# A change to a kernel

A Trainium2 kernel in Tile. Each change is traced through the code before it is run; then its result is given, and at the end why.

## The inputs

From the reference program:

~~~python
D_MODEL = 1024
BATCH = 1
SEQ = 1024
DEPTH = 1
MIX_WIDTH = D_MODEL
POOL_WIDTH = MIX_WIDTH // 2
POOL_WINDOWS = (2, 4, 8, 16)
N_POOL_GROUPS = len(POOL_WINDOWS)
POOL_GROUP = POOL_WIDTH // N_POOL_GROUPS
NA_WIDTH = MIX_WIDTH - POOL_WIDTH
NA_HEAD_DIM = 64
NA_HEADS = NA_WIDTH // NA_HEAD_DIM
GRID_W = 64
WIN_ROWS = 8
WIN_COLS = 16
COL_BLOCK = 16
COL_BAND = 2 * WIN_COLS
N_COL_BLOCKS = GRID_W // COL_BLOCK
D_FF = 4 * D_MODEL
IN_WIDTH = POOL_WIDTH + 3 * NA_WIDTH
EPS = 1e-6
kernel_name = "hybrid_pool_neighbourhood_attn_block"
_drawn_inputs = setup_inputs
def setup_inputs(seed: int = 0) -> dict:
    key = jax.random.key(seed)
    ks = jax.random.split(key, 12)
    f32 = jnp.float32
    x = jax.random.normal(ks[0], (BATCH, SEQ, D_MODEL), f32)
    norm_mix_g = 1.0 + 0.02 * jax.random.normal(ks[1], (DEPTH, D_MODEL), f32)
    w_in = jax.random.normal(ks[2], (DEPTH, D_MODEL, IN_WIDTH), f32) * D_MODEL ** -0.5
    w_pool = jax.random.normal(ks[3], (DEPTH, N_POOL_GROUPS, POOL_GROUP, POOL_GROUP), f32) * POOL_GROUP ** -0.5
    pool_scale = 1.0 + 0.1 * jax.random.normal(ks[4], (DEPTH, POOL_WIDTH), f32)
    rpb = 0.5 * jax.random.normal(ks[5], (DEPTH, NA_HEADS, 2 * WIN_ROWS - 1, 2 * WIN_COLS - 1), f32)
    w_out = jax.random.normal(ks[6], (DEPTH, MIX_WIDTH, D_MODEL), f32) * MIX_WIDTH ** -0.5
    norm_mlp_g = 1.0 + 0.02 * jax.random.normal(ks[7], (DEPTH, D_MODEL), f32)
    w_up = jax.random.normal(ks[8], (DEPTH, D_MODEL, D_FF), f32) * D_MODEL ** -0.5
    w_down = jax.random.normal(ks[9], (DEPTH, D_FF, D_MODEL), f32) * D_FF ** -0.5
    final_g = 1.0 + 0.02 * jax.random.normal(ks[10], (D_MODEL,), f32)
    return {"x": x, "norm_mix_g": norm_mix_g, "w_in": w_in, "w_pool": w_pool,
            "pool_scale": pool_scale, "rpb": rpb, "w_out": w_out,
            "norm_mlp_g": norm_mlp_g, "w_up": w_up, "w_down": w_down,
            "final_g": final_g}
def setup_inputs(seed=0):
    import zlib
    import numpy as np
    out = dict(_drawn_inputs(seed))
    spreads = {}
    factors = {'norm_mix_g': 4.407, 'norm_mlp_g': 3.445, 'final_g': 2.916}
    for name, (base, spread) in spreads.items():
        noise = np.random.default_rng([zlib.crc32(name.encode()), seed]).standard_normal(out[name].shape)
        drawn = base * np.exp(spread * noise) if base else spread * noise
        out[name] = __import__('jax').numpy.asarray(drawn.astype(out[name].dtype))
    for name, factor in factors.items():
        out[name] = (out[name] * factor).astype(out[name].dtype)
    return out
~~~

## The kernel

This version passes the check below. Parts that the changes do not touch are left out, as marked.

~~~python
from contextlib import ExitStack
import concourse.bass as bass
import concourse.tile as tile
from concourse import mybir
from concourse.masks import make_identity
from concourse._compat import with_exitstack
F32 = mybir.dt.float32
F32R = mybir.dt.float32r
AF = mybir.ActivationFunctionType
ALU = mybir.AluOpType
PSUM = bass.MemoryType.PSUM
DRAM = bass.MemoryType.DRAM
P = 128
T = 1024
D = 1024
DFF = 4096
NC8 = 8
HALF = 512
WINDOWS = (2, 4, 8, 16)
GW = 64
EPS = 1e-6
BIG = 1e30
BANDS = ((0, 24, 0), (8, 32, 1), (24, 32, 1), (40, 24, 2))
WIDTHS = (24, 32, 24)
WOFF = (0, 24, 56)
# ... lines 26 to 32 stand in the diff
    nc = tc.nc
    x = x[0]
    w_in = w_in[0]
    w_pool = w_pool[0]
    rpb = rpb[0]
    w_out = w_out[0]
    w_up = w_up[0]
    w_down = w_down[0]
    out = out[0]
    const = ctx.enter_context(tc.tile_pool(name="const", bufs=1))
# ... lines 43 to 62 stand in the diff
    make_identity(nc, ident)
    mhalf = const.tile([P, 1], F32, name="mhalf")
    nc.gpsimd.memset(mhalf, -0.5)
    psc = const.tile([P, 4], F32, name="psc")
    ef = const.tile([P, 4, 16], F32, name="ef")
    for g, w in enumerate(WINDOWS):
# ... lines 69 to 72 left out
    def split(hi, lo, src, lo_eng=None):
        nc.scalar.copy(out=hi, in_=src)
        (lo_eng or nc.vector).tensor_tensor(out=lo, in0=src, in1=r32(hi), op=ALU.subtract)
    def rstd(ssq):
        ms = small.tile([P, 1], F32, tag="ms", name="ms")
        if len(ssq) == 2:
            nc.gpsimd.tensor_scalar(out=ms, in0=ssq[0], scalar1=ssq[1], scalar2=EPS,
                                    op0=ALU.add, op1=ALU.add)
        else:
            nc.gpsimd.tensor_scalar(out=ms, in0=ssq[0], scalar1=EPS, scalar2=None, op0=ALU.add)
# ... lines 83 to 85 left out
    def sumsq(src, scratch):
        ssq = small.tile([P, 1], F32, tag="ssq", name="ssq")
        nc.scalar.activation(out=scratch, in_=src, func=AF.Square, scale=D ** -0.5, accum_out=ssq)
        return ssq
    def normed(src, gs, hn):
        n = D // len(gs)
        cuts = [slice(k * n, (k + 1) * n) for k in range(len(gs))]
        rs = rstd([sumsq(src[:, c], hn[:, c]) for c in cuts])
        for c, g in zip(cuts, gs):
            nc.vector.scalar_tensor_tensor(out=hn[:, c], in0=src[:, c], scalar=rs, in1=g,
                                           op0=ALU.mult, op1=ALU.mult)
    def transposed(hn, hi, lo, t0, tags):
        for g in range(2):
            pt = bank(tags[g])
# ... lines 100 to 102 left out
            split(hi[g][:, :, t0:t0 + P], lo[g][:, :, t0:t0 + P],
                  pt.rearrange("p (k t) -> p k t", k=4))
    def three(ps, wh, wl, ah, al, first, last, more=False):
        nc.tensor.matmul(ps, wh, ah, start=first, stop=False, skip_group_check=more)
        yield
        nc.tensor.matmul(ps, wh, al, start=False, stop=False, skip_group_check=more)
        yield
        nc.tensor.matmul(ps, wl, ah, start=False, stop=last, skip_group_check=more)
        yield
    later = []
    def step(k):
        if later and k % 4 == 0:
            later.pop(0)()
    def flush():
        while later:
            later.pop(0)()
    def run(steps):
        for k, _ in enumerate(steps):
            step(k)
    def quads(ts):
        return [t.rearrange("p (c t) -> p c t", c=4) for t in ts]
    vd = dram.tile([T, HALF], F32, name="vd")
    ad = dram.tile([T, D], F32, name="ad")
    di = dram.tile([8, 5, 16, KR, WSUM], F32, name="di")
    df = dram.tile([8, 8, 16, 8, WSUM], F32, name="df")
    x2 = dram.tile([T, D], F32, name="x2")
    us = [dram.tile([NPAIR, P, HALF], F32, name=f"us{i}") for i in range(7)]
    def pieces(hi, lo, src, n, eng=None):
        w = src.shape[1] // n
        for k in range(n):
            sl = slice(k * w, (k + 1) * w)
            later.append(lambda sl=sl: split(hi[:, sl], lo[:, sl], src[:, sl], lo_eng=eng))
    def fetch(col):
        raw = t4("wraw").rearrange("p (c n) -> p c n", c=NC8)
        nc.sync.dma_start(out=raw, in_=w_in[:, col:col + P].rearrange("(c p) n -> p c n", p=P))
# ... lines 138 to 145 stand in the diff
        wvh = vp.tile([P, NC8, HALF], F32R, name="wvh")
        wvl = vp.tile([P, NC8, HALF], F32R, name="wvl")
        gb = vp.tile([P, D], F32, name="gb")
        ones = vp.tile([1, P], F32, name="ones")
        grow = vp.tile([1, D], F32, name="grow")
        xts, raws = [], []
        def load_x(tt, parts=1):
            xt = t4("xt")
            n = D // parts
            for k in range(parts):
                nc.sync.dma_start(out=xt[:, k * n:(k + 1) * n],
                                  in_=x[tt * P:(tt + 1) * P, k * n:(k + 1) * n])
            xts.append(xt)
        tb = pv.enter_context(tc.tile_pool(name="tb", bufs=1))
        p0 = tb.tile([8, 15, 72], F32, name="p0")
        strip = tb.tile([P, 15, 32], F32, name="strip")
        nc.gpsimd.memset(ones, 1.0)
        nc.vector.memset(p0, 0.0)
# ... lines 164 to 170 stand in the diff
            if i == 1:
                load_x(1)
        nc.sync.dma_start(out=p0[:, :, 32:63], in_=rpb)
        with nc.allow_non_contiguous_dma(reason="512 scales"):
            nc.sync.dma_start(out=psc, in_=pool_scale.rearrange("o (g p) -> p (o g)", p=P))
        for tt in range(2, NC8):
            load_x(tt)
        gps = [bank("O") for _ in range(2)]
        for nh, ps in enumerate(gps):
            nc.tensor.matmul(ps, ones, grow[:, nh * HALF:(nh + 1) * HALF], start=True, stop=True)
        def norm_x(tt):
            hn = hp_.tile([P, D], F32, tag="hn", name="hn")
            normed(xts[tt], gps if tt == 0 else [gb], hn)
            return hn
        def project_v(tt):
            tsl = slice(tt * P, (tt + 1) * P)
            ps = bank("pp")
            for c in range(NC8):
                g, k = divmod(c, 4)
                run(three(ps, hh[g][:, k, tsl], hl[g][:, k, tsl], wvh[:, c, :], wvl[:, c, :],
                          c == 0, c == NC8 - 1))
            vs = t2("vs")
            nc.scalar.copy(out=vs, in_=ps)
            nc.sync.dma_start(out=vd[tsl, :], in_=vs)
        transposed(norm_x(0), hh, hl, 0, ("S", "T"))
        for nh, ps in enumerate(gps):
            nc.scalar.copy(out=gb[:, nh * HALF:(nh + 1) * HALF], in_=ps)
        nc.vector.tensor_scalar(out=p0, in0=p0, scalar1=-1.0, scalar2=None, op0=ALU.mult)
        for b in range(16):
            nc.sync.dma_start(out=strip[8 * b:8 * b + 8], in_=p0[:, :, 39 - b:71 - b])
        for c in range(NC8):
            split(wvh[:, c, :], wvl[:, c, :], raws[c // 2][:, c % 2, :])
# ... lines 203 to 248 left out
        hn = norm_x(1)
        for tt in range(NC8):
            if tt + 1 < NC8:
                transposed(hn, hh, hl, (tt + 1) * P, ("S", "T"))
            if tt + 2 < NC8:
                hn = norm_x(tt + 2)
# ... lines 255 to 257 left out
            if tt == 3:
                weights.append(fetch(cols.pop(0)))
# ... lines 260 to 264 left out
    def project(w, pss, chunks=range(NC8), blocked=False):
        for th, ps in pss:
            sl = slice(th * HALF, (th + 1) * HALF)
            for c in chunks:
                g, k = divmod(c, 4)
                ah, al = hh[g][:, k, sl], hl[g][:, k, sl]
# ... lines 271 to 273 left out
                yield from three(ps, w[0][:, c, :], w[1][:, c, :], ah, al, c == 0, c == NC8 - 1)
    mixed = {}
    def pool_group(g, loaded):
        w = WINDOWS[g]
        wgt = loaded()
        u = t4w("u")
        nc.gpsimd.memset(u[:, 0:8], 0.0)
        nc.gpsimd.memset(u[:, 1032:1040], 0.0)
        for th in range(2):
            ps = bank("pp")
            yield from project(wgt, [(th, ps)])
            nc.scalar.copy(out=u[:, 8 + th * HALF:8 + (th + 1) * HALF], in_=ps)
        wg = k2.tile([P, 512], F32, tag="k2", name="wr")[:, :P]
# ... lines 287 to 297 stand in the diff
            s = sums[-1]
            nl, nr = w // 2, w // 2 - 1
            nc.vector.tensor_tensor(out=s[:, 8:8 + nl], in0=s[:, 8:8 + nl], in1=ef[:, g, 0:nl], op=ALU.mult)
            if nr:
                nc.vector.tensor_tensor(out=s[:, 1032 - nr:1032], in0=s[:, 1032 - nr:1032],
                                        in1=ef[:, g, 8:8 + nr], op=ALU.mult)
            nc.vector.scalar_tensor_tensor(out=u[:, 8:1032], in0=s[:, 8:1032], scalar=1.0 / w,
                                           in1=u[:, 8:1032], op0=ALU.mult, op1=ALU.subtract)
        def weights_split():
            split(wgs[:, :P], wgs[:, P:2 * P], wg)
        def parts(k):
            if k == 0:
                plh.append(t4("plh", F32R))
                pll.append(t4("pll", F32R))
            sl = slice(k * HALF, (k + 1) * HALF)
            split(plh[0][:, sl], pll[0][:, sl], u[:, 8 + k * HALF:8 + (k + 1) * HALF])
        chain = [first]
        k, lo, hi = 1, 1, 1040
        while 2 * k < w:
            lo, hi = lo + k, hi - k
            chain.append(lambda k=k, lo=lo, hi=hi: double(k, lo, hi))
            k *= 2
        later.extend(chain + [mean, weights_split, lambda: parts(0), lambda: parts(1)])
        def last():
            mixed[g] = t4("mx")
            for th in range(2):
                sl = slice(th * HALF, (th + 1) * HALF)
                ps = bank("pp")
                yield from three(ps, wgs[:, :P], wgs[:, P:2 * P], plh[0][:, sl], pll[0][:, sl], True, True)
                nc.scalar.activation(out=mixed[g][:, sl], in_=ps, func=AF.Copy, scale=psc[:, g:g + 1])
        return last
    with ExitStack() as pt_:
        bp = pt_.enter_context(tc.tile_pool(name="bp", bufs=1))
        qk = pt_.enter_context(tc.tile_pool(name="qk", bufs=12))
        sp = pt_.enter_context(tc.tile_pool(name="sp", bufs=4))
# ... lines 333 to 346 left out
        def load_v(hp, j):
            c0, w, _ = BANDS[j]
            raw = t2("vraw").rearrange("p (c n) -> p c n", c=4)
            for c in range(4):
                src = bass.AP(vd.tensor, vd.offset + (c * 4 * GW + c0) * HALF + hp * P,
# ... lines 352 to 360 left out
        def tq(name):
            return qk.tile([P, T], F32R, tag="qk", name=name)
        def side(e):
            return slice(64 * e, 64 * e + 64), slice(64 - 64 * e, 128 - 64 * e)
        ready = {}
        def project_qk(hp, loaded, last_first=False):
# ... lines 367 to 382 left out
            def evac(th, ps):
                sl = slice(th * HALF, (th + 1) * HALF)
# ... lines 385 to 403 left out
        tiles = [(hp, j, e, rb) for hp in range(4) for j in range(4) for e in range(2) for rb in range(2)]
        bs, vraw, vhls, state = [], {}, {}, {}
# ... lines 406 to 427 left out
        def softmax(i, s, mn):
# ... lines 429 to 434 left out
            nc.gpsimd.tensor_scalar(out=s[:, :n], in0=s[:, :n], scalar1=ri,
                                    scalar2=1.0, op0=ALU.mult, op1=ALU.mult)
        def turned(i, s):
            w = BANDS[tiles[i][1]][1]
            pt = bank("T")
            for c in range(3):
                nc.tensor.transpose(pt[:4 * w, c * P:(c + 1) * P], s[:, c * 4 * w:(c + 1) * 4 * w], ident)
            pth = sp.tile([P, 3, 2, P], F32R, tag="pth", name="pth", bufs=2)
            split(pth[:4 * w, :, 0, :], pth[:4 * w, :, 1, :],
                  pt[:4 * w, :3 * P].rearrange("p (c q) -> p c q", c=3))
            return pth
        def values(i, pth):
            hp, j, e, rb = tiles[i]
            w = BANDS[j][1]
            if rb == 0:
                state["po"] = bank("O")
# ... lines 451 to 456 left out
        def gathered(i, po):
# ... lines 458 to 460 left out
            me, ot = side(e)
            pov = po.rearrange("p (r l q) -> p r l q", r=2, l=2)
            o1 = sp.tile([P, 2, P], F32, tag="o1", name="o1", bufs=2)
            nc.scalar.copy(out=o1[me], in_=pov[ot, :, 0, :])
            nc.vector.tensor_tensor(out=o1[me], in0=pov[me, :, 0, :], in1=o1[me], op=ALU.add)
            bv = bs[hp].rearrange("p (r c) -> p r c", c=GW)[me, :, 16 * j:16 * j + 16]
            nc.vector.tensor_tensor(
# ... lines 468 to 474 stand in the diff
            raw = t4("woraw")
            nc.sync.dma_start(out=raw, in_=w_out[i * HALF + c * P:i * HALF + (c + 1) * P, :])
            cs = slice(c * D, (c + 1) * D)
            pieces(wos[i][0][:, cs], wos[i][1][:, cs], raw, 2, nc.gpsimd if c % 2 else None)
        def out_half(ms, wo, tt, nh, ps):
            tl = slice((tt % 4) * P, (tt % 4 + 1) * P)
            for c in range(4):
# ... lines 482 to 495 stand in the diff
                        wo_chunk(1, tt // 2)
                    xt = t4("xt")
                    nc.sync.dma_start(out=xt, in_=x[tt * P:(tt + 1) * P, :])
                    for nh in range(2):
                        nsl = slice(nh * HALF, (nh + 1) * HALF)
                        ps = bank("pp")
                        yield from out_half(ma[th], wos[0], tt, nh, ps)
# ... lines 503 to 511 stand in the diff
            finish = None
            for o in order[1:]:
                if isinstance(o, str):
                    steps = project_qk(int(o[1]), loaded, o == "q3")
                else:
                    steps = pool_group(o, loaded)
                if finish:
                    for _ in range(40):
                        next(steps)
                        yield
                    flush()
# ... lines 523 to 529 stand in the diff
                    flush()
                    wo_half(0)
                finish = yield from steps
            flush()
            yield from out_pools()
# ... lines 535 to 537 left out
        run(project_qk(0, loaded))
# ... lines 539 to 541 left out
        fill = enumerate(filler())
        state["done"] = 0
        def pump(upto):
            while state["done"] < upto:
                k = next(fill, None)
                if k is None:
                    return
                state["done"] += 1
                step(k[0])
        soft, turn = {}, {}
        for i in range(len(tiles) + 3):
            if i < len(tiles):
                hp, j, e, rb = tiles[i]
                if (j, e, rb) == (0, 0, 0):
                    bs.append(t4("bt"))
                soft[i], mn = scores(i)
            if i - 2 in soft:
                turn[i - 2] = turned(i - 2, soft.pop(i - 2))
# ... lines 560 to 568 left out
            pump(at + 5)
            po = values(i - 3, turn.pop(i - 3)) if i - 3 in turn else None
            pump(at + 11)
            if po is not None:
                gathered(i - 3, po)
# ... lines 574 to 652 stand in the diff
        px[b], pe[b] = bank("pp"), bank("O")
# ... lines 654 to 665 stand in the diff
        nc.sync.dma_start(out=raws[b], in_=w_up[:, 2 * b * P:2 * (b + 1) * P]
# ... lines 667 to 680 stand in the diff
        a11, a12 = raw[:, 0:4, 0:P], raw[:, 4:8, 0:P]
        a21, a22 = raw[:, 0:4, P:2 * P], raw[:, 4:8, P:2 * P]
        src = {1: a11, 2: a12, 3: a12, 4: a22, 7: a21}.get(i)
        if i == 5:
            src = temps[b] = sp_.tile([P, 4, P], F32, tag="t", name="t", bufs=2)
            nc.vector.tensor_tensor(out=src, in0=a21, in1=a22, op=ALU.add)
        elif i == 6:
            src = temps[b]
            nc.vector.tensor_tensor(out=src, in0=src, in1=a11, op=ALU.subtract)
        elif i == 7:
            nc.vector.tensor_tensor(out=src, in0=a11, in1=src, op=ALU.subtract)
        elif i == 3:
            nc.vector.tensor_tensor(out=src, in0=src, in1=temps.pop(b), op=ALU.subtract)
        s = sp_.tile([P, 2, 4, P], F32R, tag="s", name="s")
        split(s[:, 0], s[:, 1], src)
        cuts[b, i] = s
        if i == 4 and b + 3 < NPAIR:
# ... lines 698 to 723 stand in the diff
        return c
    def stored(i, b, src):
        nc.sync.dma_start(out=us[i - 1][b], in_=src)
    def relu2(ps, other, sub=False):
        r = tu("r")
        if sub:
            nc.vector.tensor_tensor(out=r, in0=other, in1=ps, op=ALU.subtract)
        else:
            nc.vector.tensor_tensor(out=r, in0=ps, in1=other, op=ALU.add)
# ... lines 733 to 735 left out
    lazy = []
    def u_sums(b):
        sums = {}
        def one(i, x, y, op):
            def go():
                z = r12[b] if i == 7 else tu("s")
                sums[i] = z
                nc.vector.tensor_tensor(out=z, in0=x(), in1=y(), op=op)
                stored(i, b, z)
            lazy.append(go)
        one(5, lambda: r12[b], lambda: r22[b], ALU.add)
        one(6, lambda: sums[5], lambda: r11[b], ALU.subtract)
        one(7, lambda: r11[b], lambda: r12[b], ALU.subtract)
        one(3, lambda: r21[b], lambda: sums[6], ALU.subtract)
    def multiply(b, i):
        s = cuts.pop((b, i))
        if i == 1:
            px[b] = bank("pp")
            product(px[b], s, ops[1])
        elif i == 5:
            pw[b] = bank("S")
            product(pw[b], s, ops[5])
        elif i == 6:
            product(px[b], s, ops[6], True)
        elif i == 2:
            pe[b] = bank("O")
            product(pe[b], s, ops[2])
        elif i == 7:
            product(px[b], s, ops[7], True)
        elif i == 3:
            product(pw[b], s, ops[3], True)
        else:
            pz[b] = bank("T")
            product(pz[b], s, ops[4])
    def evacuate(b, i):
        if i == 1:
            m1[b] = copied(px[b], "m1")
        elif i == 5:
            m5[b] = copied(pw[b], "m5")
        elif i == 6:
            m16[b] = copied(px[b], "m16")
        elif i == 2:
            r11[b] = relu2(pe[b], m1[b])
            stored(1, b, r11[b])
        elif i == 7:
            m167[b] = copied(px[b], "m167")
            r22[b] = relu2(px[b], m5[b])
            stored(4, b, r22[b])
        elif i == 3:
            r12[b] = relu2(pw[b], m16[b])
        else:
# ... lines 787 to 826 stand in the diff
        6: ((1, 1, qr), qp, (qp, qr, qp)),
        3: (None, qr, None),
        7: (None, qq, (qq, qr, qq)),
        2: ((1, 0, qr), qr, None),
        4: (None, qp, (qp, qp, qr)),
    }
    order_d = [(i, b) for i in plan for b in range(NPAIR)]
    loaded_u, cut_d = {}, {}
# ... lines 835 to 863 stand in the diff
    def save(ps, name):
        out = kept(name)
        for tt in range(4):
            nc.scalar.copy(out=out[tt], in_=ps[tt])
        return out
# ... lines 869 to 893 stand in the diff
                c[1] = save(pa, "m1")
            elif i == 5:
                c[5] = save(pb, "m5")
            elif i == 6:
                c[16] = save(pa, "m16")
# ... lines 899 to 904 left out
                added(c[1], pb)
        elif b == 2:
            if i == 5:
                residual(c[1], 0, 0)
            elif i == 6:
# ... lines 910 to 926 stand in the diff
            load_d(*order_d[n + LOADS])
        if n + CUTS < len(order_d):
            cut_pair(*order_d[n + CUTS])
        if b == 0:
            if i in (1, 4):
                pa = [bank(t) for t in TAGS]
            elif i in (5, 2):
                pb = [bank(t) for t in TAGS]
        ps = pa if i in (1, 6, 7, 4) else pb
        more = i in (6, 3, 7)
        if i == 4 and b >= NPAIR - STAGGERED:
            held[b] = cut_d.pop((i, b))
            continue
        s, t = cut_d.pop((i, b))
        for tt in range(4):
            four(s, t, tt, ps, b == 0, b == NPAIR - 1, more)
        after(i, b)
    for tt in range(4):
        for b, (s, t) in held.items():
# ... lines 946 to 954 stand in the diff
        nc.scalar.dma_start(out=out[rows, HALF:], in_=y[:, HALF:])
        nc.vector.tensor_scalar(out=y[:, :HALF], in0=z, scalar1=rs, scalar2=None, op0=ALU.mult)
        nc.sync.dma_start(out=out[rows, :HALF], in_=y[:, :HALF])
_INS = ['x', 'norm_mix_g', 'w_in', 'w_pool', 'pool_scale', 'rpb', 'w_out',
        'norm_mlp_g', 'w_up', 'w_down', 'final_g']
_OUTS = [((1, 1024, 1024), 'float32')]
def kernel(**inputs):
# ... lines 962 to 968 left out
    for name in _INS:
        a = _np.ascontiguousarray(inputs[name])
        arrays[f"in_{name}_dram"] = a
        args.append(nc.dram_tensor(f"in_{name}_dram", a.shape, _mybir.dt.from_np(a.dtype), kind="ExternalInput").ap())
    for i, (shape, dtype) in enumerate(_OUTS):
        dt = _mybir.dt.from_np(_np.dtype(dtype))
        args.append(nc.dram_tensor(f"out_{i}_dram", shape, dt, kind="ExternalOutput").ap())
# ... lines 976 to 979 left out
~~~

## The check

Each version is built for the chip and then run in the instruction-level simulator with its race detector on. The run must end, and the outputs must be finite and agree with the reference within bounds. A version can fail by a data race, a semaphore race, a deadlock, NaN or inf, wrong values, a read of memory that it has not written, or a refusal by the build. The simulator fills memory that was never written with NaN and refuses most reads of bytes that still belong to an earlier tile. Tile gives a tile its slot at its first write; tiles of one tag take their slots in the order in which the code first writes them, while other ready work may be reordered; a deadlock over slots is found when the kernel is built. The race detector takes semaphore waits and drains, with what follows from them, as order. Queue order serves between TensorE's matmuls and transposes, except in the row-tile case below; on another engine it does not order a compute instruction's write after an earlier compute instruction's read, whatever the distance. It also counts as data races, when nothing orders them, two engines on one PSUM bank and 32-partition quadrant, reads included; two matmuls from different row tiles of one tiling mode into one bank and quadrant; and two Pool instructions in which different Q7 cores both read or both write the same 16 partitions, the cores being counted from each operand's start partition. A wait on an engine's compute instruction covers its earlier compute instructions. Most reads of SBUF or PSUM bytes last written under another tensor's name are refused, padding included.

## Change 1, to the kernel above

~~~diff
--- before.py
+++ after.py
@@ -26,7 +26,10 @@
 WSUM = 80
 KR = 12
 NPAIR = 16
+NARROW, WIDE = 12, 4
+PAD = 72
 EARLY = 2
+LOADS, CUTS, STAGGERED = 10, 4, 4
 @with_exitstack
 def block_kernel(ctx, tc, x, norm_mix_g, w_in, w_pool, pool_scale, rpb, w_out,
                  norm_mlp_g, w_up, w_down, final_g, out):
@@ -43,20 +46,39 @@
     dram = ctx.enter_context(tc.tile_pool(name="dram", bufs=1, space=DRAM))
     psum = ctx.enter_context(tc.tile_pool(name="psum", bufs=2, space=PSUM))
     small = ctx.enter_context(tc.tile_pool(name="small", bufs=4))
+    pad = ctx.enter_context(tc.tile_pool(name="pad", bufs=1))
+    pad.tile([P, PAD], F32, name="padding")
+    ka = ctx.enter_context(tc.tile_pool(name="ka", bufs=2, side="right", reuse_waits="tile"))
+    k2 = ctx.enter_context(tc.tile_pool(name="k2", bufs=4, side="right"))
     first = ExitStack()
-    k2 = first.enter_context(tc.tile_pool(name="k2", bufs=4, side="right"))
-    k4 = first.enter_context(tc.tile_pool(name="k4", bufs=16, side="right"))
-    k16 = first.enter_context(tc.tile_pool(name="k16", bufs=4, side="right"))
+    kb = first.enter_context(tc.tile_pool(name="kb", bufs=2, side="right"))
+    k4 = first.enter_context(tc.tile_pool(name="k4", bufs=1, side="right"))
     def bank(tag):
         return psum.tile([P, 512], F32, tag=tag, name=f"ps_{tag}")
     def t2(name, dt=F32):
         return k2.tile([P, 512], dt, tag="k2", name=name)
+    turn4 = [0, 0, 0]
+    slot_of, free4 = {}, []
+    def at4(i, name, dt=F32, n=1024):
+        t = k4.tile([P, n if i < NARROW else 1152], dt, tag=f"k4_{i}", name=name)
+        t = t if i < NARROW else t[:, :n]
+        slot_of[id(t)] = i, t
+        return t
     def t4(name, dt=F32):
-        return k4.tile([P, 1024], dt, tag="k4", name=name)
-    def t4w(name):
-        return k4.tile([P, 1040], F32, tag="k4", name=name)
-    def t16(name):
-        return k16.tile([P, 4096], F32R, tag="k16", name=name)
+        i = turn4[0] % NARROW
+        turn4[0] += 1
+        return at4(i, name, dt)
+    def t4w(name, k=1):
+        i = NARROW + 2 * (k - 1) + turn4[k] % 2
+        turn4[k] += 1
+        return at4(i, name, n=1040)
+    def take4(name, dt=F32):
+        return at4(free4.pop(0), name, dt)
+    def give4(*ts):
+        for t in ts:
+            free4.append(slot_of[id(t)][0])
+    def t16(pool, name):
+        return pool.tile([P, 4096], F32R, tag="k16", name=name)
     def r32(ap):
         return ap.bitcast(F32)
     ident = const.tile([P, P], F32, name="ident")
@@ -138,8 +160,7 @@
         wh = t4("wh", F32R).rearrange("p (c n) -> p c n", c=NC8)
         wl = t4("wl", F32R).rearrange("p (c n) -> p c n", c=NC8)
         return wh, wl, raw
-    hh = quads([t16("hh0"), t16("hh1")])
-    hl = quads([t16("hl0"), t16("hl1")])
+    hh, hl = zip(*[quads([t16(k, "hh"), t16(k, "hl")]) for k in (ka, kb)])
     with ExitStack() as pv:
         vp = pv.enter_context(tc.tile_pool(name="vp", bufs=1))
         hp_ = pv.enter_context(tc.tile_pool(name="hn", bufs=2))
@@ -164,7 +185,7 @@
         nc.scalar.dma_start(out=grow, in_=norm_mix_g)
         load_x(0, 2)
         for i in range(4):
-            raw = t4("wvraw").rearrange("p (c n) -> p c n", c=2)
+            raw = at4(NARROW + i, "wvraw").rearrange("p (c n) -> p c n", c=2)
             nc.sync.dma_start(out=raw, in_=w_in[2 * i * P:2 * (i + 1) * P, 1536:2048]
                               .rearrange("(c p) n -> p c n", p=P))
             raws.append(raw)
@@ -287,11 +308,11 @@
         nc.sync.dma_start(out=wg, in_=w_pool[g])
         wgs = k2.tile([P, 512], F32R, tag="k2", name="wgs")
         plh, pll = [], []
-        sums = [u, t4w("ps0")]
+        sums = [u, t4w("ps0", 2)]
         def first():
             nc.vector.tensor_tensor(out=sums[1][:, 1:1040], in0=u[:, 0:1039], in1=u[:, 1:1040], op=ALU.add)
         def double(k, lo, hi):
-            s, d = sums[-1], t4w("ps1")
+            s, d = sums[-1], t4w("ps1", 2)
             nc.vector.tensor_tensor(out=d[:, lo:hi], in0=s[:, lo - k:hi - k], in1=s[:, lo + k:hi + k], op=ALU.add)
             sums.append(d)
         def mean():
@@ -468,7 +489,7 @@
                 out=bv, in0=pov[me, :, 1, :].rearrange("p r (a b) -> p r a b", b=16),
                 in1=o1[me].rearrange("p r (a b) -> p (r a) b", b=16), op=ALU.add)
         def wo_half(i):
-            wos[i] = t16("woh"), t16("wol")
+            wos[i] = t16(ka, "woh"), t16(ka, "wol")
             for c in range(4):
                 wo_chunk(i, c)
         def wo_chunk(i, c):
@@ -482,14 +503,18 @@
                 sl = slice(c * D + nh * HALF, c * D + (nh + 1) * HALF)
                 yield from three(ps, ms[c][:, 0, tl], ms[c][:, 1, tl], wo[0][:, sl], wo[1][:, sl],
                                  c == 0, c == 3)
-        def m_split(src, th, pool, tag, eng=None):
-            m = pool.tile([P, 1024], F32R, tag=tag, name="msp").rearrange("p (l t) -> p l t", l=2)
-            split(m[:, 0, :], m[:, 1, :], src[:, th * HALF:(th + 1) * HALF], lo_eng=eng)
+        def m_split(src, th, t):
+            m = t.rearrange("p (l t) -> p l t", l=2)
+            split(m[:, 0, :], m[:, 1, :], src[:, th * HALF:(th + 1) * HALF])
             return m
+        mts = []
+        def m_attn(h, th, t):
+            mts.append(t)
+            mb[th].append(m_split(bs[h], th, t))
         wos = {}
         ma, mb = [[], []], [[], []]
         def out_pools():
-            wos[1] = t16("woh"), t16("wol")
+            wos[1] = t16(kb, "woh"), t16(kb, "wol")
             for th in range(2):
                 for tt in range(4 * th, 4 * th + 4):
                     if tt % 2 == 0:
@@ -503,9 +528,9 @@
                         nc.vector.tensor_tensor(out=xt[:, nsl], in0=ps, in1=xt[:, nsl], op=ALU.add)
                     nc.sync.dma_start(out=ad[tt * P:(tt + 1) * P, :], in_=xt)
                     if th == 0:
-                        later.append(lambda g=tt: ma[1].append(m_split(mixed[g], 1, qk, "qk")))
+                        later.append(lambda g=tt: ma[1].append(m_split(mixed[g], 1, tq("msp"))))
                     elif tt < 7:
-                        later.append(lambda h=tt - 4: mb[0].append(m_split(bs[h], 0, k4, "k4")))
+                        later.append(lambda h=tt - 4: m_attn(h, 0, t4("msp", F32R)))
                 if th == 0:
                     flush()
         def filler():
@@ -523,7 +548,7 @@
                     yield from finish()
                     finish = None
                 if o == "q3":
-                    later.extend(lambda g=g: ma[0].append(m_split(mixed[g], 0, k4, "k4")) for g in range(4))
+                    later.extend(lambda g=g: ma[0].append(m_split(mixed[g], 0, t4("msp", F32R))) for g in range(4))
                     for _ in range(32):
                         next(steps)
                         yield
@@ -574,79 +599,106 @@
         for _, k in fill:
             step(0)
         flush()
-        mb[0].append(m_split(bs[3], 0, k4, "k4"))
-    hbs = ExitStack()
-    hb = hbs.enter_context(tc.tile_pool(name="hb", bufs=3, reuse_waits="tile"))
-    ue = hbs.enter_context(tc.tile_pool(name="ue", bufs=EARLY, reuse_waits="tile"))
-    hrs = ExitStack()
-    hrp = hrs.enter_context(tc.tile_pool(name="hr", bufs=4, reuse_waits="tile"))
+        m_attn(3, 0, t4("msp", F32R))
+    hb = ctx.enter_context(tc.tile_pool(name="hb", bufs=5, reuse_waits="tile"))
     def t_op(pool):
-        return pool.tile([P, 2, 4, HALF], F32R, tag="h", name="hop")
-    ops = {i: t_op(hb) for i in (1, 2, 5)}
-    b11r, b21r, t2r, b22r = [hrp.tile([P, 4, HALF], F32, tag="hr", name="hr") for _ in range(4)]
+        return pool.tile([P, 2, 4, HALF], F32R, tag="h" if pool is hb else "k16", name="hop")
+    ops = {i: t_op(hb) for i in (1, 5, 2, 3, 4)}
+    ops.update({i: t_op(ka) for i in (6, 7)})
+    live = {slot_of[id(t)][0] for t in mts + bs}
+    free4.extend(i for i in [(turn4[0] + k) % NARROW for k in range(NARROW)] + [*range(NARROW, NARROW + WIDE)]
+                 if i not in live)
     def load_early(b):
-        raw = t4("uraw").rearrange("p (c n) -> p c n", c=NC8)
+        t = take4("uraw")
+        raw = t.rearrange("p (c n) -> p c n", c=NC8)
         nc.sync.dma_start(out=raw, in_=w_up[:, 2 * b * P:(2 * b + 1) * P]
                           .rearrange("(c p) n -> p c n", p=P))
+        return t, raw
+    def split_early(t, raw):
         out = []
         for k in range(2):
-            s = t4("us", F32R).rearrange("p (l c n) -> p l c n", l=2, c=4)
+            s = take4("us", F32R).rearrange("p (l c n) -> p l c n", l=2, c=4)
             split(s[:, 0], s[:, 1], raw[:, 4 * k:4 * k + 4, :])
             out.append(s)
+        give4(t)
         return out
     def product(ps, s, t, more=False):
         for c in range(4):
             run(three(ps, s[:, 0, c], s[:, 1, c], t[:, 0, c], t[:, 1, c], c == 0 and not more, c == 3, more))
-    def h2t(hn, tt):
+    def op_split(i, tsl, src):
+        split(ops[i][:, 0, :, tsl], ops[i][:, 1, :, tsl], src)
+    halves = {}
+    def h2t(hn, tt, parts=(0, 1)):
         th, t0 = divmod(tt, 4)
         tsl = slice(t0 * P, (t0 + 1) * P)
-        pts = []
-        for g in range(2):
-            pt = bank("ST"[g])
-            for k in range(4):
-                c = 4 * g + k
-                nc.tensor.transpose(pt[:, k * P:(k + 1) * P], hn[:, c * P:(c + 1) * P], ident)
-            pts.append(pt.rearrange("p (k t) -> p k t", k=4))
-        if th == 0:
-            for pv, raw, o in zip(pts, (b11r, b21r), (ops[1], ops[2])):
-                nc.scalar.copy(out=raw[:, :, tsl], in_=pv)
-                split(o[:, 0, :, tsl], o[:, 1, :, tsl], raw[:, :, tsl])
-        else:
-            t1 = t2("t1").rearrange("p (k t) -> p k t", k=4)
-            nc.vector.tensor_tensor(out=t1, in0=pts[0], in1=b11r[:, :, tsl], op=ALU.subtract)
-            nc.vector.tensor_tensor(out=t2r[:, :, tsl], in0=pts[1], in1=t1, op=ALU.subtract)
-            nc.scalar.copy(out=b22r[:, :, tsl], in_=pts[1])
-            split(ops[5][:, 0, :, tsl], ops[5][:, 1, :, tsl], t1)
-    gb2 = t4("gb2")
+        if 0 in parts:
+            pts = []
+            for g in range(2):
+                pt = bank("ST"[g])
+                for k in range(4):
+                    c = 4 * g + k
+                    nc.tensor.transpose(pt[:, k * P:(k + 1) * P], hn[:, c * P:(c + 1) * P], ident)
+                pts.append(pt.rearrange("p (k t) -> p k t", k=4))
+            if th == 0:
+                halves[t0] = []
+                for i, pv in zip((1, 2), pts):
+                    b = t2("b").rearrange("p (k t) -> p k t", k=4)
+                    nc.scalar.copy(out=b, in_=pv)
+                    op_split(i, tsl, b)
+                    halves[t0].append(b)
+                return
+            tt1, tt2 = [t2("t").rearrange("p (k t) -> p k t", k=4) for _ in range(2)]
+            nc.vector.tensor_tensor(out=tt1, in0=pts[0], in1=halves[t0][0], op=ALU.subtract)
+            op_split(5, tsl, tt1)
+            nc.vector.tensor_tensor(out=tt2, in0=pts[1], in1=tt1, op=ALU.subtract)
+            op_split(6, tsl, tt2)
+            halves[t0] += [tt2, pts[1]]
+        if 1 in parts and th == 1:
+            b11, b21, tt2, b22 = halves.pop(t0)
+            nc.vector.tensor_tensor(out=b11, in0=tt2, in1=b11, op=ALU.subtract)
+            op_split(7, tsl, b11)
+            op_split(3, tsl, b22)
+            nc.vector.tensor_tensor(out=b21, in0=tt2, in1=b21, op=ALU.subtract)
+            op_split(4, tsl, b21)
+    gb2 = take4("gb2")
     nc.sync.dma_start(out=gb2, in_=norm_mlp_g[0].partition_broadcast(P))
-    acc = []
-    hn = None
-    early = []
-    def load_acc(tt):
-        a = t4("acc")
-        nc.sync.dma_start(out=a, in_=ad[tt * P:(tt + 1) * P, :])
-        acc.append(a)
+    acc = {}
+    before = None
+    raw_early, early = [], []
+    tiles_o = [0, 4, 1, 5, 2, 3, 6, 7]
+    def load_acc(k):
+        if k < NC8:
+            tt = tiles_o[k]
+            a = acc[tt] = take4("acc")
+            nc.sync.dma_start(out=a, in_=ad[tt * P:(tt + 1) * P, :])
     load_acc(0)
     load_acc(1)
-    for th in range(2):
-        for tt in range(4 * th, 4 * th + 4):
-            a = acc[tt]
-            if tt + 2 < NC8:
-                load_acc(tt + 2)
-            for nh in range(2):
-                nsl = slice(nh * HALF, (nh + 1) * HALF)
-                ps = bank(("pp", "O")[tt % 2])
-                run(out_half(mb[th], wos[1], tt, nh, ps))
-                nc.vector.tensor_tensor(out=a[:, nsl], in0=ps, in1=a[:, nsl], op=ALU.add)
-            nc.sync.dma_start(out=x2[tt * P:(tt + 1) * P, :], in_=a)
-            if hn is not None:
-                h2t(hn, tt - 1)
-            hn = t4("hn2")
-            normed(a, [gb2], hn)
-            if th == 0:
-                mb[1].append(m_split(bs[tt], 1, k4, "k4"))
-            if tt in (4, 5):
-                early.append(load_early(tt - 4))
+    for n, tt in enumerate(tiles_o):
+        a = acc[tt]
+        for nh in range(2):
+            nsl = slice(nh * HALF, (nh + 1) * HALF)
+            ps = bank(("pp", "O")[n % 2])
+            run(out_half(mb[tt // 4], wos[1], tt, nh, ps))
+            nc.vector.tensor_tensor(out=a[:, nsl], in0=ps, in1=a[:, nsl], op=ALU.add)
+        nc.sync.dma_start(out=x2[tt * P:(tt + 1) * P, :], in_=a)
+        if before:
+            h2t(*before)
+            give4(before[0])
+        hn = take4("hn2")
+        normed(a, [gb2], hn)
+        give4(a)
+        before = hn, tt
+        if n == 0:
+            for h in range(4):
+                m_attn(h, 1, take4("msp", F32R))
+            give4(*bs)
+        load_acc(n + 2)
+        if tt == 3:
+            give4(*mts[:4])
+        if n >= NC8 - EARLY - 1 and len(raw_early) < EARLY:
+            raw_early.append(load_early(len(raw_early)))
+        if n >= NC8 - EARLY:
+            early.append(split_early(*raw_early[len(early)]))
     ctx.enter_context(tc.manual_schedule())
     px, pe, pw, pz = {}, {}, {}, {}
     for b in range(EARLY):
@@ -654,12 +706,11 @@
         product(px[b], early[b][0], ops[1])
         product(pe[b], early[b][1], ops[2])
         if b == 0:
-            h2t(hn, NC8 - 1)
+            h2t(*before, (0,))
     first.close()
-    ups = ExitStack()
-    hc = ups.enter_context(tc.tile_pool(name="hc", bufs=4, side="right", reuse_waits="tile"))
-    wr = ups.enter_context(tc.tile_pool(name="wr", bufs=3, side="right", reuse_waits="tile"))
-    sp_ = ups.enter_context(tc.tile_pool(name="sp_", bufs=10, side="right", reuse_waits="tile"))
+    u2 = ctx.enter_context(tc.tile_pool(name="u2", bufs=16, side="right", reuse_waits="tile"))
+    wr = ctx.enter_context(tc.tile_pool(name="wr", bufs=3, side="right", reuse_waits="tile"))
+    sp_ = ctx.enter_context(tc.tile_pool(name="sp_", bufs=10, side="right", reuse_waits="tile"))
     raws, temps = {}, {}
     def load_up(b):
         raws[b] = wr.tile([P, NC8, 2 * P], F32, tag="raw", name="wraw")
@@ -667,14 +718,6 @@
                           .rearrange("(c p) n -> p c n", p=P))
     for b in range(3):
         load_up(b)
-    def t_split(i, src):
-        o = ops[i] = t_op(hc)
-        for k in range(2):
-            split(o[:, 0, 2 * k:2 * k + 2], o[:, 1, 2 * k:2 * k + 2], src[:, 2 * k:2 * k + 2])
-    def t_sum(dst, x, y):
-        for k in range(2):
-            sl = slice(2 * k, 2 * k + 2)
-            nc.vector.tensor_tensor(out=dst[:, sl], in0=x[:, sl], in1=y[:, sl], op=ALU.subtract)
     cuts = {}
     def cut(b, i):
         raw = raws[b]
@@ -698,26 +741,16 @@
             load_up(b + 3)
     m1, m5, m16, m167 = {}, {}, {}, {}
     r11, r12, r21, r22 = {}, {}, {}, {}
-    cut(0, 5)
-    t_split(6, t2r)
-    cut(0, 6)
-    cut(1, 5)
-    for b in range(EARLY):
-        m1[b] = ue.tile([P, HALF], F32, tag="ue", name="m1")
-        nc.scalar.copy(out=m1[b], in_=px[b])
-    t_sum(b11r, t2r, b11r)
-    t_split(7, b11r)
-    cut(1, 6)
-    t_split(3, b22r)
-    cut(0, 7)
-    cut(0, 3)
-    t_sum(b21r, t2r, b21r)
-    t_split(4, b21r)
-    hrs.close()
-    u2s = ExitStack()
-    u2 = u2s.enter_context(tc.tile_pool(name="u2", bufs=16, reuse_waits="tile"))
     def tu(name):
         return u2.tile([P, HALF], F32, tag="u", name=name)
+    cut(0, 5)
+    cut(0, 6)
+    for b in range(EARLY):
+        m1[b] = tu("m1")
+        nc.scalar.copy(out=m1[b], in_=px[b])
+    cut(1, 5)
+    cut(1, 6)
+    h2t(*before, (1,))
     def copied(ps, name):
         c = tu(name)
         nc.scalar.copy(out=c, in_=ps)
@@ -787,40 +820,19 @@
             r21[b] = relu2(pz[b], m167[b], sub=True)
             stored(2, b, r21[b])
             u_sums(b)
-    seq = [(0, 5), (0, 6), (1, 5), (1, 6), (0, 7), (0, 3), (0, 4), (1, 7), (1, 3), (1, 4)]
-    seq += [(b, i) for b in range(EARLY, NPAIR) for i in (1, 5, 6, 2, 7, 3, 4)]
-    done = set(cuts)
-    queue = [x for x in seq if x not in done]
-    for n, x in enumerate(seq):
-        while queue and seq.index(queue[0]) <= n + 5:
-            cut(*queue.pop(0))
-        multiply(*x)
-        if n >= 1:
-            evacuate(*seq[n - 1])
-            if n == 2:
-                for b in range(EARLY):
-                    evacuate(b, 2)
-        if lazy and x[1] != 7:
-            lazy.pop(0)()
-    evacuate(*seq[-1])
-    while lazy:
-        lazy.pop(0)()
-    ups.close()
-    u2s.close()
-    hbs.close()
-    cs = ctx.enter_context(tc.tile_pool(name="cs", bufs=1, side="right", reuse_waits="tile"))
-    fin = ctx.enter_context(tc.tile_pool(name="fin", bufs=2, side="right", reuse_waits="tile"))
-    st = ctx.enter_context(tc.tile_pool(name="st", bufs=12, side="right", reuse_waits="tile"))
-    ur = ctx.enter_context(tc.tile_pool(name="ur", bufs=6, side="right", reuse_waits="tile"))
-    pq = ctx.enter_context(tc.tile_pool(name="pq", bufs=6, reuse_waits="tile"))
     wd = w_down.rearrange("(b k p) (j n) -> k j p b n", k=2, p=P, j=2)
-    def quarter():
-        ts = [pq.tile([P, 8, HALF], F32, tag="pq", name="pq") for _ in range(2)]
-        return lambda b, n=1: ts[b // 8][:, b % 8:b % 8 + n, :]
+    def quarter(*homes):
+        ts = [None, None]
+        def part(b, n=1):
+            k = b // 8
+            if ts[k] is None:
+                pool = homes[k]
+                ts[k] = pool.tile([P, 8, HALF], F32, tag="h" if pool is hb else "k16", name="pq")
+            return ts[k][:, b % 8:b % 8 + n, :]
+        return part
     def kept(name):
-        return [cs.tile([P, HALF], F32, name=f"{name}{tt}") for tt in range(4)]
-    qp, qq = quarter(), quarter()
-    qr = quarter()
+        return [tu(name) for _ in range(4)]
+    qp, qq, qr = quarter(hb, hb), quarter(ka, hb), quarter(ka, hb)
     plan = {
         1: ((0, 0, qp), qp, None),
         5: ((0, 1, qq), qp, (qp, qq, qp)),
@@ -835,29 +847,57 @@
     def load_d(i, b):
         if b % 2:
             return
+        if b % 4 == 0:
+            loaded_u[i, b // 4] = wr.tile([P, 4, HALF], F32, tag="raw", name="ur")
+        u = loaded_u[i, b // 4][:, b % 4:b % 4 + 2]
         if plan[i][0]:
             k, j, dst = plan[i][0]
             nc.sync.dma_start(out=dst(b, 2), in_=wd[k, j][:, b:b + 2, :])
-        u = loaded_u[i, b // 2] = ur.tile([P, 2, HALF], F32, tag="ur", name="ur")
         nc.sync.dma_start(out=u, in_=us[i - 1][b:b + 2].rearrange("b p n -> p b n"))
     def cut_pair(i, b):
         _, right, total = plan[i]
-        u = loaded_u[i, b // 2]
+        u = loaded_u[i, b // 4]
         if total:
             dst, x, y = total
             nc.vector.tensor_tensor(out=dst(b), in0=x(b), in1=y(b), op=ALU.subtract)
         out = []
-        for src in (u[:, b % 2:b % 2 + 1, :], right(b)):
-            t = st.tile([P, 2, HALF], F32R, tag="st", name="st")
+        for src in (u[:, b % 4:b % 4 + 1, :], right(b)):
+            t = sp_.tile([P, 2, HALF], F32R, tag="s", name="st")
             split(t[:, 0:1], t[:, 1:2], src)
             out.append(t)
         cut_d[i, b] = out
+    seq = [(0, 5), (0, 6), (1, 5), (1, 6), (0, 7), (0, 3), (0, 4), (1, 7), (1, 3), (1, 4)]
+    seq += [(b, i) for b in range(EARLY, NPAIR) for i in (1, 5, 6, 2, 7, 3, 4)]
+    done = set(cuts)
+    queue = [x for x in seq if x not in done]
+    loads, splits = order_d[:LOADS], order_d[:CUTS]
+    for n, x in enumerate(seq):
+        while queue and seq.index(queue[0]) <= n + 5:
+            cut(*queue.pop(0))
+        multiply(*x)
+        if n >= 1:
+            evacuate(*seq[n - 1])
+            if n == 2:
+                for b in range(EARLY):
+                    evacuate(b, 2)
+        if lazy and x[1] != 7:
+            lazy.pop(0)()
+        left = len(seq) - 1 - n
+        if left <= 5:
+            for _ in range(2):
+                if loads:
+                    load_d(*loads.pop(0))
+        if left <= 2:
+            cut_pair(*splits.pop(0))
+    evacuate(*seq[-1])
+    while lazy:
+        lazy.pop(0)()
     def four(s, t, tt, ps, first, last, more):
         tl = slice(tt * P, (tt + 1) * P)
         run(three(ps[tt], s[:, 0, tl], s[:, 1, tl], t[:, 0], t[:, 1], first and not more, last, more))
     def residual(c, th, j):
         for tt in range(4):
-            x = fin.tile([P, HALF], F32, tag="x2", name="x2t")
+            x = t2("x2t")
             row = (4 * th + tt) * P
             nc.sync.dma_start(out=x, in_=x2[row:row + P, j * HALF:(j + 1) * HALF])
             nc.gpsimd.tensor_tensor(out=c[tt], in0=c[tt], in1=x, op=ALU.add)
@@ -869,25 +909,24 @@
     def added(c, ps):
         for tt in range(4):
             nc.vector.tensor_tensor(out=c[tt], in0=ps[tt], in1=c[tt], op=ALU.add)
-    gbf = cs.tile([P, D], F32, name="gbf")
     TAGS = ("pp", "O", "S", "T")
     held, c = {}, {}
-    ssq22 = []
+    ssq22, gf, ys = [], [], []
     def finished(tt):
-        y = fin.tile([P, D], F32, tag="y", name="y")
+        y = ys[tt % 2]
         ssq = [sumsq(c[k][tt], y[:, nh * HALF:(nh + 1) * HALF]) for nh, k in enumerate((1, 16))]
         rs = rstd(ssq)
         for nh, k in enumerate((1, 16)):
             nsl = slice(nh * HALF, (nh + 1) * HALF)
             nc.vector.scalar_tensor_tensor(out=y[:, nsl], in0=c[k][tt], scalar=rs,
-                                           in1=gbf[:, nsl], op0=ALU.mult, op1=ALU.mult)
+                                           in1=gf[0][:, nsl], op0=ALU.mult, op1=ALU.mult)
         nc.sync.dma_start(out=out[tt * P:(tt + 1) * P, :], in_=y)
     def prepared(tt):
-        scr = fin.tile([P, HALF], F32, tag="x2", name="scr")
-        q = cs.tile([P, 1], F32, name=f"q{tt}")
+        scr = t2("scr")
+        q = const.tile([P, 1], F32, name=f"q{tt}")
         nc.scalar.activation(out=scr, in_=c[5][tt], func=AF.Square, scale=D ** -0.5, accum_out=q)
         ssq22.append(q)
-        nc.vector.tensor_tensor(out=c[5][tt], in0=c[5][tt], in1=gbf[:, HALF:], op=ALU.mult)
+        nc.vector.tensor_tensor(out=c[5][tt], in0=c[5][tt], in1=gf[0][:, HALF:], op=ALU.mult)
     def after(i, b):
         if b == NPAIR - 1:
             if i == 1:
@@ -910,17 +949,17 @@
                 residual(c[5], 1, 1)
             elif i == 3:
                 residual(c[16], 0, 1)
-                nc.sync.dma_start(out=gbf, in_=final_g.partition_broadcast(P))
+                misc = hb.tile([P, 4, D], F32, tag="h", name="misc")
+                gf.append(misc[:, 0])
+                ys.extend([misc[:, 1], misc[:, 2]])
+                nc.sync.dma_start(out=gf[0], in_=final_g.partition_broadcast(P))
             elif i == 2:
                 residual(c[167], 1, 0)
         if i == 2 and b in (5, 7, 9, 11):
             prepared((b - 5) // 2)
         if i == 4 and b in (1, 3, 5, 7):
             finished((b - 1) // 2)
-    LOADS, CUTS, STAGGERED = 10, 4, 5
-    for x in order_d[:LOADS]:
-        load_d(*x)
-    for x in order_d[:CUTS]:
+    for x in splits:
         cut_pair(*x)
     for n, (i, b) in enumerate(order_d):
         if n + LOADS < len(order_d):
@@ -946,9 +985,9 @@
             four(s, t, tt, pa, False, b == NPAIR - 1, False)
         z = c[167][tt]
         nc.vector.tensor_tensor(out=z, in0=z, in1=pa[tt], op=ALU.subtract)
-        y = fin.tile([P, D], F32, tag="y", name="y")
+        y = ys[tt % 2]
         ssq = sumsq(z, y[:, :HALF])
-        nc.vector.tensor_tensor(out=z, in0=z, in1=gbf[:, :HALF], op=ALU.mult)
+        nc.vector.tensor_tensor(out=z, in0=z, in1=gf[0][:, :HALF], op=ALU.mult)
         rs = rstd([ssq, ssq22[tt]])
         rows = slice((4 + tt) * P, (5 + tt) * P)
         nc.scalar.mul(out=y[:, HALF:], in_=c[5][tt], mul=rs)
~~~

### Trace

1. Hunks, in the diff's order.
 - Constants: NARROW, WIDE, PAD, LOADS, CUTS and STAGGERED (now 4).
 - Pools: `pad` (288 B), `ka` (2 × 16 KiB) and `k2` (4 × 2 KiB, tag "k2") now live on `ctx`. `kb` and a `k4` of 16 single-slot tags sit in `first`. Helpers are `at4`, `take4`, `give4`.
 - `hh`/`hl` come from `ka` and `kb`; the `wvraw` tiles use slots 12 to 15; pool sums use `t4w(..., 2)`.
 - `wo_half`, `m_split` and `m_attn`: homes of the output weights and of the split activations.
 - MLP entry: `hb` has 5 slots plus two operands in `ka`; `hr`, `ue` and `hc` are gone. `h2t` is rewritten to keep its halves in `k2`. The row-tile order is `tiles_o`.
 - Up stage: `u2`, `wr`, `sp_` on the right; `m1` in `u2`; `t_split` and `t_sum` are removed.
 - Down stage: quarters in `hb`/`ka`, kept tiles in `u2`, loads in `wr`, splits in `sp_`, loads and cuts begun before the up stage ends. `misc` in `hb` replaces `gbf` and `y`.

2. Space, MLP entry. `ka` 32768 + `k2` 8192 + `kb` 32768 + `k4` (12 × 4096 + 4 × 4608 = 67584) + `hb` 81920 + `pad` 288 = 223520 B. The new total is smaller, so this phase fits.

3. Space, up and down stages. `ka` 32768 + `k2` 8192 + `hb` 81920 + `u2` 32768 + `wr` 24576 + `sp_` (10 × 4096 + 2 × 2048 = 45056) + `pad` 288 = 225568 B. Four `q` tiles add 128 B if padded to 32 B each, giving 225696 B. That is still 608 B below the earlier peak. The attention phase grows by 1440 B with these `q` tiles; its `bp` and `sp` tiles are partly left out, so that total cannot be formed.

4. Single-slot `k4` tags. Is a `take4` slot still held by a live tile? `live` is built from `mts + bs`, four `msp` tiles and four `bt` tiles, so at least 8 of 16 indices are free at first. `gb2` takes one and `acc` 0 and 1 take two, leaving at least 5. At n=0 `hn2` takes one; `give4(a)` returns one; four `msp` leave at least 1; `give4(*bs)` brings it to at least 5. `load_acc(2)` leaves at least 4. No empty pop appears here. A tile taken after `give4` follows the old tile's reads in code where no other live tile shares its index, so its slot wait is then met by earlier instructions.

5. `h2t` and the slots of `k2`. The pool is `k2 = ctx.enter_context(tc.tile_pool(name="k2", bufs=4, side="right"))`, and `t2` always uses tag "k2", so four tiles at most are live. For th=0 each call writes two tiles and keeps both: `b = t2("b")...`, `halves[t0].append(b)`. For th=1 each call writes two more, `tt1, tt2 = [t2("t")... for _ in range(2)]`, and the kept pair is last read by `nc.vector.tensor_tensor(out=b11, in0=tt2, in1=b11, ...)` and the matching `b21` line, with their splits.

6. First trips. `tiles_o = [0, 4, 1, 5, 2, 3, 6, 7]`, and `h2t(*before)` keeps that order one step late.
 - tt=0: two tiles held.
 - tt=4 (t0=0): tt1 and tt2 make four. `halves.pop(0)` is then used up and all four are released.
 - tt=1, then tt=5: the same, a peak of four.
 These trips close with exactly the pool's size.

7. Middle trips. tt=2 writes two tiles into `halves[2]`. The next entry is 3, not 6, so tt=3 writes two more into `halves[3]`. All four slots are held: b11(2), b21(2), b11(3), b21(3).

8. Next, `h2t` for tt=6 (t0=2). Its first vector instruction is `out=tt1, in0=pts[0], in1=halves[t0][0]`, the first write of tt1, which needs a fifth slot. Can any of the four be released before it?
 - b11(2) is read by this very instruction, and later by the `out=b11, in0=tt2` line. That line needs tt2, which needs tt1.
 - b21(2) is read by `out=b21, in0=tt2, in1=b21`, also after tt2.
 - b11(3) and b21(3) are read only in `h2t` for tt=7. That call's tt1 and tt2 carry the same tag and are first written after tt=6's.
 No release is possible, so the wait is a cycle.

9. Could reordering help? The b tiles of tt=3 precede tt1(6) in code, and one tag is first written in code order, so tt1(6) cannot overtake them. Could `t2` reach another pool? It names `k2` alone, and `k2.tile` is called elsewhere only for earlier tiles. The deferral `h2t(*before, (0,))` applies only to tt=7 and frees nothing earlier. The cycle stands on every schedule.

10. Remaining places, briefly.
 - `u2` in the down stage: four saved sets of four make 16 kept tiles, if the left-out lines of `after` save one set.
 - `sp_`: the pairs n to n+4 need ten tiles, which is the pool. At the end pairs 12 to 15 hold eight.
 - `misc` in `hb` must wait for an operand or quarter there to end; this comes after the fault and does not alter it.
 - `op_split(3, tsl, b22)` reads PSUM from ScalarE and VectorE, which is legal for both.

11. Weighing. The slot cycle on tag "k2" at row tile 6 is certain and depends on no data or timing. It is met when the slots are assigned, before anything runs. The attention-phase space is only unknown. The forecast is a deadlock over the four `k2` slots, found at the build.

Verdict before the run: it deadlocks (chance of passing: 3 in 100).

### Result

The version deadlocked.

~~~text
DeadlockException: Deadlock detected!
Tile vhl_1232 (needed by I-1233, InstTensorCopy from kernel.py::96) is waiting for a slot of tag 'k4_9' of pool 'k4' (bufs=1); all of that tag's slots are held by bt_857.
Tile wraw_2027 (needed by I-2028, InstDMACopy from kernel.py::159) is waiting for a slot of tag 'k4_6' of pool 'k4' (bufs=1); all of that tag's slots are held by vhl_1576.
Tile pth_1530 (needed by I-1531, InstTensorCopy from kernel.py::96) is waiting for a slot of tag 'pth' (without tag= or offset=, a tile's tag is its name) of pool 'sp' (bufs=2); all of that tag's slots are held by pth_1456, pth_1494.
Tile wraw_2222 (needed by I-2223, InstDMACopy from kernel.py::159) is waiting for a slot of tag 'k4_0' of pool 'k4' (bufs=1); all of that tag's slots are held by vhl_1766.
Tile ps_T_1608 (needed by I-1609, InstMatmult from kernel.py::462) is waiting for a slot of tag 'T' of pool 'psum' (bufs=2); all of that tag's slots are held by ps_T_1526, ps_T_1564.
Tile s_1710 (needed by I-1712, InstCustomDveAnt from kernel.py::441) is waiting for a slot of tag 's' (without tag= or offset=, a tile's tag is its name) of pool 'sp' (bufs=4); all of that tag's slots are held by s_1523, s_1561, s_1605, s_1677.
Tile vhl_1930 (needed by I-1931, InstTensorCopy from kernel.py::96) is waiting for a slot of tag 'k4_5' of pool 'k4' (bufs=1); all of that tag's slots are held by mx_1549.
Tile ps_S_1793 (needed by I-1794, InstMatmult from kernel.py::435) is waiting for a slot of tag 'S' of pool 'psum' (bufs=2); all of that tag's slots are held by ps_S_1707, ps_S_1748.
Tile wr_2204 (needed by I-2205, InstDMACopy from kernel.py::308) is waiting for a slot of tag 'k2' of pool 'k2' (bufs=4); all of that tag's slots are held by vraw_1062, vraw_1769, vraw_1933, vraw_2112.
If the tiles on a line above must be live at the same time, raise bufs= for their tag or give some of them another tag.
  line 1015, in kernel: with _tile.TileContext(nc, schedule_with_timeline_sim=True) as tc:
~~~

## Trying a fix

The first line says vhl_1232 waits for k4_9, whose one slot bt_857 holds; on another line vhl_1930 waits for k4_5 behind mx_1549. `t4` now picks tag `turn4[0] % NARROW`, so every twelfth call returns to a tag whatever lives there. A `bt` tile lives until `m_attn` at MLP entry, long past twelve calls; other free slots cannot help. Step 4 examined only `take4`. The repair must let Tile pick any free slot: one tag with NARROW + WIDE slots, as before the change, at 66560 B instead of 67584 B. Reserving indices would rest on left-out callers. The index bookkeeping then has no meaning and goes. Steps 7 and 8 also hold: row tiles 2 and 3 fill `k2` before 6, so while the kept halves stay in the four slots of `k2`, `tiles_o` must close each pair.

~~~diff
--- before.py
+++ after.py
@@ -53,29 +53,14 @@
     first = ExitStack()
     kb = first.enter_context(tc.tile_pool(name="kb", bufs=2, side="right"))
-    k4 = first.enter_context(tc.tile_pool(name="k4", bufs=1, side="right"))
+    k4 = first.enter_context(tc.tile_pool(name="k4", bufs=NARROW + WIDE, side="right"))
     def bank(tag):
         return psum.tile([P, 512], F32, tag=tag, name=f"ps_{tag}")
     def t2(name, dt=F32):
         return k2.tile([P, 512], dt, tag="k2", name=name)
-    turn4 = [0, 0, 0]
-    slot_of, free4 = {}, []
-    def at4(i, name, dt=F32, n=1024):
-        t = k4.tile([P, n if i < NARROW else 1152], dt, tag=f"k4_{i}", name=name)
-        t = t if i < NARROW else t[:, :n]
-        slot_of[id(t)] = i, t
-        return t
     def t4(name, dt=F32):
-        i = turn4[0] % NARROW
-        turn4[0] += 1
-        return at4(i, name, dt)
-    def t4w(name, k=1):
-        i = NARROW + 2 * (k - 1) + turn4[k] % 2
-        turn4[k] += 1
-        return at4(i, name, n=1040)
-    def take4(name, dt=F32):
-        return at4(free4.pop(0), name, dt)
-    def give4(*ts):
-        for t in ts:
-            free4.append(slot_of[id(t)][0])
+        return k4.tile([P, 1024], dt, tag="k4", name=name)
+    def t4w(name):
+        return k4.tile([P, 1040], F32, tag="k4", name=name)
+    take4 = t4
     def t16(pool, name):
         return pool.tile([P, 4096], F32R, tag="k16", name=name)
@@ -186,5 +171,5 @@
         load_x(0, 2)
         for i in range(4):
-            raw = at4(NARROW + i, "wvraw").rearrange("p (c n) -> p c n", c=2)
+            raw = t4("wvraw").rearrange("p (c n) -> p c n", c=2)
             nc.sync.dma_start(out=raw, in_=w_in[2 * i * P:2 * (i + 1) * P, 1536:2048]
                               .rearrange("(c p) n -> p c n", p=P))
@@ -309,9 +294,9 @@
         wgs = k2.tile([P, 512], F32R, tag="k2", name="wgs")
         plh, pll = [], []
-        sums = [u, t4w("ps0", 2)]
+        sums = [u, t4w("ps0")]
         def first():
             nc.vector.tensor_tensor(out=sums[1][:, 1:1040], in0=u[:, 0:1039], in1=u[:, 1:1040], op=ALU.add)
         def double(k, lo, hi):
-            s, d = sums[-1], t4w("ps1", 2)
+            s, d = sums[-1], t4w("ps1")
             nc.vector.tensor_tensor(out=d[:, lo:hi], in0=s[:, lo - k:hi - k], in1=s[:, lo + k:hi + k], op=ALU.add)
             sums.append(d)
@@ -606,7 +591,4 @@
     ops = {i: t_op(hb) for i in (1, 5, 2, 3, 4)}
     ops.update({i: t_op(ka) for i in (6, 7)})
-    live = {slot_of[id(t)][0] for t in mts + bs}
-    free4.extend(i for i in [(turn4[0] + k) % NARROW for k in range(NARROW)] + [*range(NARROW, NARROW + WIDE)]
-                 if i not in live)
     def load_early(b):
         t = take4("uraw")
@@ -621,5 +603,4 @@
             split(s[:, 0], s[:, 1], raw[:, 4 * k:4 * k + 4, :])
             out.append(s)
-        give4(t)
         return out
     def product(ps, s, t, more=False):
@@ -666,5 +647,5 @@
     before = None
     raw_early, early = [], []
-    tiles_o = [0, 4, 1, 5, 2, 3, 6, 7]
+    tiles_o = [0, 4, 1, 5, 2, 6, 3, 7]
     def load_acc(k):
         if k < NC8:
@@ -684,16 +665,11 @@
         if before:
             h2t(*before)
-            give4(before[0])
         hn = take4("hn2")
         normed(a, [gb2], hn)
-        give4(a)
         before = hn, tt
         if n == 0:
             for h in range(4):
                 m_attn(h, 1, take4("msp", F32R))
-            give4(*bs)
         load_acc(n + 2)
-        if tt == 3:
-            give4(*mts[:4])
         if n >= NC8 - EARLY - 1 and len(raw_early) < EARLY:
             raw_early.append(load_early(len(raw_early)))
~~~

The attention phase regains its earlier sixteen-slot sharing, so no tile waits on one chosen index. At MLP entry the counted live tiles stay below sixteen, and every `k2` pair closes at four. Space falls by 1024 B there. The risk lies in faults that the deadlock hid: the left-out lines, the fixed homes of the output weights, the attention-phase total, and the new up and down stages. These look sound where printed, so a pass is likelier than not. Chance of passing: 77 in 100.

The patched version passed the check.

The run confirms the patch as a whole, though not on a chip. The shared `k4` tag and the reordered `tiles_o` came together, so neither is proven alone. The patch cures the slot fault. It gives up the single-slot tags with their `take4`/`give4` bookkeeping, a small part of the change, and leaves `mts` and the `t` returned by `load_early` as unused remnants.

## Why change 1 failed

A single-slot tag admits a new tile only when its holder is released, while a shared tag takes any released slot. The rule comes from the code and the message. Before the change one `k4` tag with `bufs=16` served these tiles. Now `bt_857` holds 'k4_9' while `vhl_1232` waits for it, and a `bt` tile is read again by `m_attn` at the MLP entry, after the attention work in the code. The lines that write and read the `vhl` tiles are left out, so the whole circle of waits is not traced here; the message gives only the slot waits. For `k2` the rule is that a row tile may begin only if four slots hold its tiles and the kept halves; the earlier `h2t` kept its halves in `hr`.

On a chip. The build stops while the instructions are being ordered, so no program exists and nothing reaches a chip.

The trace in hindsight. The outcome was forecast rightly, by a cause other than the reported one: the trace blamed four `k2` slots in `h2t`, while the build stopped on rotating `k4` tags in the attention phase.

Step 4 is too narrow: "a tile taken after `give4` follows the old tile's reads in code" covers `take4` alone, and the `t4` rotation was not followed.

The slot count of steps 7 to 9 is right. Step 8 is wrong only in saying that b11(3) and b21(3) are read only in `h2t` for tt=7: `op_split` also reads them in the call for tt=3. Their last reads do come at tt=7, so the cycle stands. These steps describe a likely second fault, which no run showed by itself; the patched version avoids it by putting row tile 6 before 3. The `u2` item of step 10 rested on left-out lines of `after`, as the step itself says.

To carry over. When a change replaces one shared tag of many buffers by a rotation over single-slot tags, run the rotation past every long-lived tile, since the counter returns to its slot whether or not other slots are free. Such a return is only a wait where the holder can still be released, and a deadlock where that release depends on the tile that waits.
